# A change to a kernel

A Trainium2 kernel in Tile for eight cores. Each change is traced through the code before it is run; then its result is given, and at the end why.

## The inputs

From the reference program:

~~~python
D_MODEL = 1024
BATCH = 1
SEQ = 1024
DEPTH = 1
CHUNK = 64
D_MIX = D_MODEL
HEAD_DIM = 64
SGU_WIDTH = D_MIX // 4
SGU_HEADS = SGU_WIDTH // HEAD_DIM
SGU_BLOCK = 128
S5_WIDTH = D_MIX // 4
S5_GROUP = 16
S5_N_GROUPS = S5_WIDTH // S5_GROUP
S5_STATE = 64
S5_DT_MIN = 0.001
S5_DT_MAX = 0.1
ATTN_WIDTH = D_MIX // 2
ATTN_HEADS = ATTN_WIDTH // HEAD_DIM
BAND_CHUNKS = 9
BAND = BAND_CHUNKS * CHUNK
MAX_REL = 256
IN_COLS = 2 * SGU_WIDTH + S5_WIDTH + 3 * ATTN_WIDTH
OUT_NORM_GROUP = 64
N_EXPERT_GROUPS = 4
EXPERTS_PER_GROUP = 4
N_EXPERTS = N_EXPERT_GROUPS * EXPERTS_PER_GROUP
TOP_K = 2
D_EXPERT = D_MODEL // 4
EPS = 1e-6
NEG_INF = -1e30
kernel_name = "hybrid_chunk_causal_parallel_heads_hmoe"
~~~

The reference program's inputs, by name, type and shape, before any split over the cores:

~~~text
x: bfloat16 [1, 1024, 1024]
norm_mix: bfloat16 [1, 1024]
w_in: bfloat16 [1, 1024, 2304]
sgu_norm: bfloat16 [1, 256]
sgu_w: bfloat16 [1, 4, 128, 128]
sgu_b: bfloat16 [1, 4, 128]
s5_lambda_re: bfloat16 [1, 16, 64]
s5_lambda_im: bfloat16 [1, 16, 64]
s5_log_dt: bfloat16 [1, 16]
s5_b_re: bfloat16 [1, 16, 64, 16]
s5_b_im: bfloat16 [1, 16, 64, 16]
s5_c_re: bfloat16 [1, 16, 16, 64]
s5_c_im: bfloat16 [1, 16, 16, 64]
s5_d: bfloat16 [1, 256]
s5_glu_w: bfloat16 [1, 256, 256]
s5_glu_b: bfloat16 [1, 256]
q_norm: bfloat16 [1, 64]
k_norm: bfloat16 [1, 64]
rel_bias: bfloat16 [1, 8, 513]
out_norm: bfloat16 [1, 1024]
w_out: bfloat16 [1, 1024, 1024]
norm_ffn: bfloat16 [1, 1024]
router_group_w: bfloat16 [1, 1024, 4]
router_group_b: bfloat16 [1, 4]
router_expert_w: bfloat16 [1, 4, 1024, 4]
router_expert_b: bfloat16 [1, 4, 4]
w_gate: bfloat16 [1, 16, 1024, 256]
w_up: bfloat16 [1, 16, 1024, 256]
w_down: bfloat16 [1, 16, 256, 1024]
~~~

## The kernel

This version passes the check below. Parts that the changes do not touch are left out, as marked.

~~~python
import ml_dtypes
import numpy as np
import concourse.bass as bass
from concourse import mybir
from concourse.libnrt import CoreAddress, get_dma_mask_from_physical, logical_to_physical_core_id
G8 = [list(range(8))]
BF = mybir.dt.bfloat16
F16 = mybir.dt.float16
F32 = mybir.dt.float32
U32 = mybir.dt.uint32
A = mybir.AluOpType
ACT = mybir.ActivationFunctionType
X = mybir.AxisListType.X
EPS = 1e-6
CAP = 64
def input_shard_spec():
    c8 = ("core_a", "core_b", "hbm")
    s = {"rel_bias": (None, c8, None)}
    for k in ("s5_lambda_re", "s5_lambda_im"):
        s[k] = (None, c8, None)
    s["s5_log_dt"] = (None, c8)
    for k in ("s5_b_re", "s5_b_im", "s5_c_re", "s5_c_im"):
        s[k] = (None, c8, None, None)
    s["s5_d"] = (None, c8)
    return s
def _const_table():
    t = np.zeros((128, 1160), np.float32)
    i = np.arange(128)
    t[:, 0:128] = np.eye(128)
    t[:, 128:256] = np.eye(128)[::-1]
    t[:, 256:384] = (i[:, None] <= i[None, :])
    t[:, 384:640] = np.arange(256)[None, :]
    for e in range(4):
        t[e, 640 + 128 * e:640 + 128 * (e + 1)] = 1.0
    t[:, 1152:1156] = np.arange(4)[None, :] * 64.0 - 1.0
    t[:, 1156] = 1.0
    return t.astype(ml_dtypes.bfloat16)
def kernel(tc, ins, outs):
    nc = tc.nc
    out = outs[0]
    V, S, T, GP, SP = nc.vector, nc.scalar, nc.tensor, nc.gpsimd, nc.sync
    from contextlib import ExitStack
    with ExitStack() as es:
        E = mybir.EngineType
        es.enter_context(tc.manual_schedule(engines={E.SP, E.PE, E.DVE, E.Activation, E.Pool}))
        pool = es.enter_context(tc.tile_pool(name="sb", bufs=1))
        work = es.enter_context(tc.tile_pool(name="wk", bufs=2))
        psum = es.enter_context(tc.tile_pool(name="ps", bufs=1, space=bass.MemoryType.PSUM))
        def one(shape, dt, name="pone"):
            return psum.tile(shape, dt, name=name, tag="one", bufs=4)
        def big(shape, dt, name="pbig"):
            return psum.tile(shape, dt, name=name, tag="big", bufs=2)
        def sb(shape, dt, name, tag=None):
            return pool.tile(shape, dt, name=name, tag=tag or name)
        cst = sb([128, 1160], BF, "cst")
        ct = nc.inline_tensor(_const_table(), name="ctab")
        ident, J, UT, iota = cst[:, 0:128], cst[:, 128:256], cst[:, 256:384], cst[:, 384:640]
        goff = cst[:, 1152:1156]
        s5p = sb([128, 4], BF, "s5p")
        rows = sb([32, 128], BF, "rows")
        pid = SP.partition_id()
        xown = sb([128, 1024], BF, "xown")
        SP.dma_start(out=xown[:], in_=ins["x"][0, bass.ds(pid * 128, 128), :])
        S.dma_start(out=cst[:, 0:256], in_=ct[:, 0:256])
        S.dma_start(out=rows[0:8, :], in_=ins["norm_mix"][0].rearrange("(k p) -> k p", p=128))
        S.dma_start(out=rows[8:16, :], in_=ins["norm_ffn"][0].rearrange("(k p) -> k p", p=128))
        GP.dma_start(out=s5p[:, 0:1], in_=ins["s5_lambda_re"][0].rearrange("g p -> (g p)").unsqueeze(1))
        GP.dma_start(out=s5p[:, 1:2], in_=ins["s5_lambda_im"][0].rearrange("g p -> (g p)").unsqueeze(1))
        for g in range(2):
            GP.dma_start(out=s5p[64 * g:64 * g + 64, 2:3], in_=ins["s5_log_dt"][0, g:g + 1].partition_broadcast(64))
        crow = sb([128, 128], BF, "crow", "Pm")
        GP.dma_start(out=crow[:], in_=ct[:, 384:512])
        erow = sb([1, 1024], BF, "erow", "uv")
        GP.dma_start(out=erow[:, 0:384], in_=ins["rel_bias"][0, 0:1, 129:513])
# ... lines 75 to 79 left out
        def bcast_row(eng, name, ap, n):
            t = sb([128, n], BF, name)
            eng.dma_start(out=t[:], in_=ap.partition_broadcast(128))
            return t
# ... lines 84 to 91 left out
        def rsqrt_(ap):
            n = ap.free_size()
            GP.tensor_tensor(out=ap, in0=ap, in1=nhalf[:, 0:n].rearrange("p (a b) -> p a b", a=ap.shape[1])
                             if len(ap.shape) == 3 else nhalf[:, 0:n], op=A.pow)
# ... lines 96 to 103 left out
        for k in range(8):
            T.transpose(pt[:, k, :], xown[:, 128 * k:128 * (k + 1)], ident)
        S.activation(out=junk[:], in_=xown[:], func=ACT.Square, accum_out=xsf[:, 512:513])
        V.tensor_copy(out=xoT[:], in_=pt[:])
        with tc.collective(replica_groups=G8, shared_outs=[xgf[:]], sems=1) as cc:
# ... lines 109 to 115 left out
        edram = nc.dram_tensor("edram", [1, 1024], BF)
        H = sb([128, 640], BF, "H")
        eap = edram[:, :]
        V.tensor_copy(out=erow[:, 384:1024], in_=erow[:, 383:384].broadcast_to([1, 640]))
        GP.dma_start(out=edram[:, :], in_=erow[:])
# ... lines 121 to 130 left out
        gluw = sb([128, 2, 256], BF, "gluw")
        rb = sb([128, 20], BF, "rb")
        loads = []
        for q, nm_ in enumerate(("re", "im")):
# ... lines 135 to 147 left out
        loads += [
            (wown[:], ins["w_out"][0, bass.ds(pid * 128, 128), :]),
            (glub[:], ins["s5_glu_b"][0:1, :]),
            (gluw[:], ins["s5_glu_w"][0].rearrange("(k p) c -> p k c", p=128)),
            (cst[:, 256:1160], ct[:, 256:1160]),
            (rb[:, 0:4], ins["router_group_b"][0].partition_broadcast(128)),
            (rb[:, 4:20], ins["router_expert_b"][0].rearrange("g e -> (g e)").partition_broadcast(128)),
        ]
        def ld(n):
            for _ in range(n):
                if loads:
                    dst, src = loads.pop(0)
                    SP.dma_start(out=dst, in_=src, allow_slow_non_contiguous=True)
        wout = sb([128, 8, 1024], BF, "wout")
        paced = []
# ... lines 163 to 165 left out
        def weight(nm_, e, base):
            return ins[nm_][0, bass.ds(base + e, 1)].rearrange("o (k p) f -> p (o k) f", p=128)
# ... lines 168 to 179 left out
        def pace(eng, n=1):
            for _ in range(n):
                if paced:
                    dst, src = paced.pop(0)
                    eng.memset(dst[0:1, 0, 0:1], 0.0)
                    SP.dma_start(out=dst, in_=src)
        gT = sb([128, 16], F32, "gT")
        pg = one([128, 16], BF, "pg")
        T.transpose(pg[:], rows[0:16, :], ident[0:16, 0:16])
        V.tensor_copy(out=gT[:], in_=pg[:])
        xog = sb([128, 8, 128], F16, "xog", "late")
        PR = sb([128, 2, 9], F32, "PR")
        GP.memset(PR[:, 0, 0:1], 1.0)
        GP.memset(PR[:, 1, 0:1], 0.0)
        SE = sb([128, 2, 8, 2, 16], F32, "SE")
        OE = sb([128, 2, 9, 2, 16], F32, "OE")
        BE = sb([128, 2, 2, 16], F32, "BE")
# ... lines 197 to 201 left out
        TM = sb([128, 2, 4, 32], F32, "TM")
# ... lines 203 to 205 left out
        GP.tensor_tensor(out=xog[:], in0=xoT[:], in1=gT[:, 0:8].unsqueeze(2).broadcast_to([128, 8, 128]), op=A.mult)
        vown, rown = sb([128, 1], F32, "vown"), sb([128, 1], F32, "rown")
        rhalf = sb([128, 1], F32, "rhalf")
        GP.tensor_scalar(out=vown[:], in0=xsf[:, 512:513], scalar1=1.0 / 1024, scalar2=EPS, op0=A.mult, op1=A.add)
        GP.tensor_tensor(out=rown[:], in0=vown[:], in1=nhalf[:, 0:1], op=A.pow)
        GP.tensor_scalar(out=rhalf[:], in0=rown[:], scalar1=0.5, scalar2=None, op0=A.mult)
        vx = sb([128, 8], F32, "vx")
        rstd = sb([128, 8], F32, "rstd")
        GP.tensor_scalar(out=vx[:].unsqueeze(2), in0=xgf[:, :, 512:513], scalar1=1.0 / 1024, scalar2=EPS, op0=A.mult, op1=A.add)
        GP.tensor_tensor(out=rstd[:], in0=vx[:], in1=nhalf[:, 0:8], op=A.pow)
        pf = sb([128, 4], F32, "pf")
        V.tensor_copy(out=pf[:, 0:3], in_=s5p[:, 0:3])
        sc = sb([128, 24], F32, "sc")
        def c1(j):
            return sc[:, j:j + 1]
        RM = 12582912.0
        P1 = 6.28125
        P2 = float(2 * np.pi - 6.28125)
        LIM = 3.1415925
        S.activation(out=c1(0), in_=pf[:, 2:3], func=ACT.Exp)
        V.tensor_tensor(out=c1(1), in0=pf[:, 0:1], in1=c1(0), op=A.mult)
# ... lines 227 to 230 left out
        S.activation(out=c1(3), in_=c1(1), func=ACT.Exp)
        rdec = sb([128, 1], F32, "rdec")
        S.activation(out=rdec[:], in_=c1(1), func=ACT.Exp, scale=8.0)
        V.tensor_tensor(out=c1(4), in0=pf[:, 1:2], in1=c1(0), op=A.mult)
        V.tensor_copy(out=c1(16), in_=c1(4))
        V.tensor_scalar(out=c1(5), in0=c1(4), scalar1=float(np.pi / 2), scalar2=None, op0=A.add)
        V.tensor_scalar(out=sc[:, 13:15], in0=sc[:, 4:6], scalar1=float(1 / (2 * np.pi)), scalar2=RM, op0=A.mult, op1=A.add)
        V.tensor_scalar(out=sc[:, 13:15], in0=sc[:, 13:15], scalar1=-RM, scalar2=None, op0=A.add)
        V.scalar_tensor_tensor(out=sc[:, 4:6], in0=sc[:, 13:15], scalar=-P1, in1=sc[:, 4:6], op0=A.mult, op1=A.add)
        V.scalar_tensor_tensor(out=sc[:, 4:6], in0=sc[:, 13:15], scalar=-P2, in1=sc[:, 4:6], op0=A.mult, op1=A.add)
        V.tensor_scalar(out=sc[:, 4:6], in0=sc[:, 4:6], scalar1=-LIM, scalar2=LIM, op0=A.max, op1=A.min)
        S.activation(out=sc[:, 6:8], in_=sc[:, 4:6], func=ACT.Sin)
        for k in range(8):
# ... lines 244 to 246 left out
        V.scalar_tensor_tensor(out=qkg[:], in0=qg[:], scalar=0.125, in1=kg[:], op0=A.mult, op1=A.mult)
        V.tensor_tensor(out=c1(9), in0=pf[:, 0:1], in1=pf[:, 0:1], op=A.mult)
        V.scalar_tensor_tensor(out=c1(9), in0=pf[:, 1:2], scalar=pf[:, 1:2], in1=c1(9), op0=A.mult, op1=A.add)
        V.reciprocal(out=c1(9), in_=c1(9))
        V.tensor_scalar(out=c1(10), in0=pf[:, 1:2], scalar1=-1.0, scalar2=None, op0=A.mult)
        id16 = sb([128, 128], F16, "id16")
        V.tensor_copy(out=id16[:], in_=ident)
        idf = sb([128, 128], F32, "idf")
        V.tensor_copy(out=idf[:], in_=ident)
        V.tensor_tensor(out=PR[:, 0, 1:2], in0=c1(7), in1=c1(3), op=A.mult)
        V.tensor_tensor(out=PR[:, 1, 1:2], in0=c1(6), in1=c1(3), op=A.mult)
        ctmp = sb([128, 2, 16], F32, "ctmp")
        def cmul(dre, dim, are, aim, bre, bim, n):
            t = ctmp[:, 0, 0:n]
            u = ctmp[:, 1, 0:n]
            V.tensor_scalar(out=t, in0=aim, scalar1=bim, scalar2=-1.0, op0=A.mult, op1=A.mult)
            V.tensor_scalar(out=u, in0=aim, scalar1=bre, scalar2=None, op0=A.mult)
            V.scalar_tensor_tensor(out=dre, in0=are, scalar=bre, in1=t, op0=A.mult, op1=A.add)
            V.scalar_tensor_tensor(out=dim, in0=are, scalar=bim, in1=u, op0=A.mult, op1=A.add)
        V.tensor_scalar(out=c1(8), in0=PR[:, 0, 1:2], scalar1=-1.0, scalar2=None, op0=A.add)
        cmul(c1(11), c1(12), c1(8), PR[:, 1, 1:2], pf[:, 0:1], c1(10), 1)
        V.tensor_scalar(out=sc[:, 11:13], in0=sc[:, 11:13], scalar1=c1(9), scalar2=None, op0=A.mult)
# ... lines 269 to 275 left out
        def cexp(dst, pw, n, b, qs=(0, 1)):
            for q in qs:
                p0 = pw[:, q, :].unsqueeze(2).broadcast_to([128, n, 16])
                p1 = pw[:, 1 - q, :].unsqueeze(2).broadcast_to([128, n, 16])
                GP.tensor_tensor(out=t1[:, 0:n, :], in0=p0, in1=b[:, 0, :].unsqueeze(1).broadcast_to([128, n, 16]), op=A.mult)
                GP.tensor_tensor(out=t2[:, 0:n, :], in0=p1, in1=b[:, 1, :].unsqueeze(1).broadcast_to([128, n, 16]), op=A.mult)
                for g in range(2):
                    ps = slice(64 * g, 64 * g + 64)
                    GP.tensor_tensor(out=dst[ps, q, :, g, :], in0=t1[ps, 0:n, :], in1=t2[ps, 0:n, :],
                                     op=A.subtract if q == 0 else A.add)
# ... lines 286 to 288 left out
        def be():
            for g in range(2):
                ps = slice(64 * g, 64 * g + 64)
                GP.tensor_copy(out=BE[ps, 0, g, :], in_=Bb[ps, 0, :])
                GP.tensor_scalar(out=BE[ps, 1, g, :], in0=Bb[ps, 1, :], scalar1=-1.0, scalar2=None, op0=A.mult)
        qk = sb([128, 8, 384], F16, "qk")
        QKT = sb([128, 3, 1024], F16, "QKT")
# ... lines 296 to 298 left out
        def proj(b):
            z = one([128, 2, 224], F32, "z")
            for u in range(2):
                i = 2 * b + u
                for k in range(8):
                    lhsT = xg[:, i, 128 * k:128 * (k + 1)]
                    T.matmul(z[:, u, :], lhsT=lhsT, rhs=whi[:, k, :], start=(k == 0), stop=False)
                    T.matmul(z[:, u, 0:128], lhsT=lhsT, rhs=wlo[:, k, :], start=False, stop=(k == 7))
            z_[b] = z
        def projA(b):
            z = z_[b]
            sq = work.tile([128, 4, 64], F32, name="sq")
            S.activation(out=sq[:].rearrange("p (u h) d -> p u (h d)", u=2), in_=z[:, :, 0:128], func=ACT.Square)
            ss = work.tile([128, 4], F32, name="ss")
            V.tensor_reduce(out=ss[:], in_=sq[:], axis=X, op=A.add)
            ev = work.tile([128, 2], F32, name="ev")
            V.tensor_scalar(out=ev[:], in0=vx[:, 2 * b:2 * b + 2], scalar1=EPS, scalar2=None, op0=A.mult)
            rq = work.tile([128, 2, 2], F32, name="rq")
            V.scalar_tensor_tensor(out=rq[:], in0=ss[:].rearrange("p (u h) -> p u h", h=2), scalar=1.0 / 64,
                                   in1=ev[:].unsqueeze(2).broadcast_to([128, 2, 2]), op0=A.mult, op1=A.add)
            rsqrt_(rq[:])
            for u in range(2):
                i = 2 * b + u
                S.activation(out=zs[:, i, :], in_=z[:, u, 192:224], func=ACT.Copy, scale=rstd[:, i:i + 1])
                SP.dma_start(out=Uc[16 * i:16 * (i + 1), :, :], in_=zs[:, i, :])
                S.activation(out=Vt[:, i, 0:64], in_=z[:, u, 128:192], func=ACT.Copy, scale=rstd[:, i:i + 1])
            rq_[b] = rq
        def projB(b):
            rq = rq_[b]
            qn = work.tile([128, 2, 2, 64], F32, name="qn")
            V.tensor_tensor(out=qn[:], in0=z_[b][:, :, 0:128].rearrange("p u (h d) -> p u h d", d=64),
                            in1=rq[:].unsqueeze(3).broadcast_to([128, 2, 2, 64]), op=A.mult)
            V.tensor_tensor(out=qn[:, :, 0, :], in0=qn[:, :, 0, :], in1=qkg[:].unsqueeze(1).broadcast_to([128, 2, 64]), op=A.mult)
            dst = qk[:, 2 * b:2 * b + 2, :].rearrange("p u (a d) -> p u a d", d=64)
            V.tensor_copy(out=dst[:, :, 0, :], in_=qn[:, :, 0, :])
            V.tensor_copy(out=dst[:, :, 2:4, :], in_=qn[:, :, 1:2, :].broadcast_to([128, 2, 2, 64]))
            V.tensor_tensor(out=dst[:, :, 1, :], in0=qn[:, :, 0, :], in1=dst[:, :, 0, :], op=A.subtract)
            V.tensor_tensor(out=dst[:, :, 4:6, :], in0=qn[:, :, 1:2, :].broadcast_to([128, 2, 2, 64]),
                            in1=dst[:, :, 2:4, :], op=A.subtract)
        def projT(b):
            for u in range(2):
                i = 2 * b + u
                pq = one([128, 3, 128], F16, "pq")
                for a in range(3):
                    T.transpose(pq[:, a, :], qk[:, i, 128 * a:128 * (a + 1)], id16[:])
                S.copy(out=QKT[:, :, 128 * i:128 * (i + 1)], in_=pq[:])
        def oe():
            GP.tensor_scalar(out=OEn[:], in0=OE[:, 1, 1:9, :, :], scalar1=-1.0, scalar2=None, op0=A.mult)
        s5cf = sb([128, 2, 16], F32, "s5cf")
        OEn = sb([128, 8, 2, 16], F32, "OEn")
        CS = sb([128, 2, 128], F32, "CS")
        SN = sb([128, 2, 128], F32, "SN")
# ... lines 351 to 366 left out
        ST = sb([128, 2, 2, 128], F32, "ST")
        KT = sb([32, 8, 32], F32, "KT")
        s5df = sb([32, 1], F32, "s5df")
        U = sb([128, 2, 128], F32, "U")
        done, sent = [], []
        def s5_st():
            for q in range(2):
                pst = one([128, 2, 128], F32, "pst")
                for hf in range(2):
                    T.transpose(pst[:, hf, :], SE[:, q, 4 * hf:4 * hf + 4, :, :].rearrange("p s g h -> p (s g h)"), idf[:])
                S.copy(out=ST[:, q, :, :], in_=pst[:])
        def gen_s5():
# ... lines 379 to 410 left out
            for ht in range(2):
# ... lines 412 to 416 left out
                T.matmul(py[:, ht, :], lhsT=OEn[:, 4 * ht:4 * ht + 4].rearrange("p t g h -> p (t g h)"),
                         rhs=Hs[:, 1, 0:128], start=False, stop=True)
            yield
            pyf = py[:].rearrange("p a b -> p (a b)")
# ... lines 421 to 433 left out
            yield
            S.copy(out=ysend[:], in_=pyt[:].rearrange("p a (b c) -> p (a b) c", c=32))
            with tc.collective(replica_groups=G8, shared_outs=[yrecv[:]], sems=1) as cc:
                inc = cc.remote_dma_broadcast_einops(yrecv[:], ysend[:], remote_sem=cc.sems[0],
# ... lines 438 to 442 left out
        def gen_s5w():
# ... lines 444 to 447 left out
            yield
            S.copy(out=KT[:], in_=pk[:])
            yield
            V.scalar_tensor_tensor(out=KT[:, 0, :], in0=idf[0:32, 0:32], scalar=s5df[:], in1=KT[:, 0, :], op0=A.mult, op1=A.add)
# ... lines 452 to 457 left out
        def oe_(q):
            cexp(OE, PR, 9, s5cf, (q,))
# ... lines 460 to 465 left out
        def gen_norm(src, dst, gain, scale, nm):
            sq_ = sb([128, 4, 64], F32, nm + "sq", "gnsq")
            S.activation(out=sq_[:].rearrange("p g d -> p (g d)"), in_=src, func=ACT.Square)
            yield
            r_ = sb([128, 4], F32, nm + "r")
            V.tensor_reduce(out=r_[:], in_=sq_[:], axis=X, op=A.add)
            V.tensor_scalar(out=r_[:], in0=r_[:], scalar1=scale * scale / 64, scalar2=EPS, op0=A.mult, op1=A.add)
            rsqrt_(r_[:])
            og = sb([128, 256], F32, nm + "g", "gnsq")
            V.tensor_tensor(out=og[:], in0=src, in1=gain, op=A.mult)
            yield 1.6
# ... lines 477 to 485 left out
        def sgu_a():
            psg = one([128, 512], F32, "psg")
            for k in range(8):
                T.matmul(psg[:], lhsT=xog[:, k, :], rhs=wsgu[:, k, :], start=(k == 0), stop=(k == 7))
            psg_.append(psg)
        def gen_sgu_gelu():
# ... lines 492 to 502 left out
            yield 1.2
            gsq = sb([128, 256], F32, "gsq", "gnsq")
            S.activation(out=gsq[:], in_=uv[:, 256:512], func=ACT.Square, accum_out=vst[:, 0:1])
            yield 0.8
            yield from gen_sgu()
        def gen_sgu():
# ... lines 509 to 511 left out
            for h in range(4):
                T.transpose(pws[:, h, :], sguw[:, h, :], ident)
            yield
            S.copy(out=wsT[:], in_=pws[:])
            GP.memset(wsT[64:128, :, 0:64], 0.0)
            pb = one([128, 4], BF, "pb")
            T.transpose(pb[:], sgub_r[:], ident[0:4, 0:4])
            yield
            V.tensor_copy(out=sgb[:], in_=pb[:])
# ... lines 521 to 523 left out
            for h in range(4):
                T.matmul(pv[:, 64 * h:64 * (h + 1)], lhsT=wsT[:, h, :], rhs=vn[:, 64 * h:64 * (h + 1)], start=True, stop=True)
            yield
            for h in range(4):
# ... lines 528 to 533 left out
        def gen_ot(c):
            pot = one([128, 2, 128], F16, "pot")
            for k in range(2):
                T.transpose(pot[:, k, :], oall[:, 256 * c + 128 * k:256 * c + 128 * (k + 1)], id16[:])
            yield
            S.copy(out=oT[:, 2 * c:2 * c + 2, :], in_=pot[:])
        wrh = sb([128, 8, 20], BF, "wrh")
        wrl = sb([128, 8, 20], BF, "wrl")
# ... lines 542 to 546 left out
        def gen_fold():
# ... lines 548 to 553 left out
            for k in range(8):
                T.transpose(ptw[:, k, :], wown[:, 128 * k:128 * (k + 1)], ident)
            yield
            wT = sb([128, 8, 128], BF, "wT", "xg")
            S.copy(out=wT[:, 0:4], in_=ptw[:, 0:4])
            yield
            S.copy(out=wT[:, 4:8], in_=ptw[:, 4:8])
            yield
            pm = one([128, 20], F32, "pm")
            for k in range(8):
                T.matmul(pm[:], lhsT=wT[:, k, :], rhs=wrh[:, k, :], start=(k == 0), stop=False)
                T.matmul(pm[:], lhsT=wT[:, k, :], rhs=wrl[:, k, :], start=False, stop=(k == 7))
            yield
            V.tensor_copy(out=Ms[:], in_=pm[:])
# ... lines 568 to 576 left out
        def att_s(i):
            j0 = max(0, i - 4)
            nb = i - j0 + 1
            nk = nb * 128
            ps = big([128, 1024], F32, "psS")
            for c0 in range(0, nk, 512):
                c1_ = min(nk, c0 + 512)
                ks = slice(j0 * 128 + c0, j0 * 128 + c1_)
                T.matmul(ps[:, c0:c1_], lhsT=QKT[:, 0, 128 * i:128 * (i + 1)], rhs=QKT[:, 1, ks], start=True, stop=False)
                T.matmul(ps[:, c0:c1_], lhsT=QKT[:, 0, 128 * i:128 * (i + 1)], rhs=QKT[:, 2, ks], start=False, stop=False)
                for c in range(c0, c1_, 128):
                    b = 4 - (nb - 1) + c // 128
                    T.matmul(ps[:, c:c + 128], lhsT=H[:, 512 - 128 * b:640 - 128 * b], rhs=J, start=False, stop=(c + 128 == c1_))
            nm = work.tile([128, 1], F32, name="nm")
            V.tensor_reduce(out=nm[:], in_=ps[:, 0:nk], axis=X, op=A.max, negate=True)
            pe = work.tile([128, 640], F16, name="pe")
            S.activation(out=pe[:, 0:nk], in_=ps[:, 0:nk], func=ACT.Exp, bias=nm[:])
            pe_[i] = pe
        def att_o(i):
            half, u = divmod(i, 4)
            j0 = max(0, i - 4)
            nb = i - j0 + 1
            ppt = one([128, 5, 128], F16, "ppt")
            for c in range(nb):
                T.transpose(ppt[:, c, :], pe_[i][:, 128 * c:128 * (c + 1)], id16[:])
            PT = work.tile([128, 5, 128], F16, name="PT")
            if i % 2:
                S.copy(out=PT[:, 0:nb, :], in_=ppt[:, 0:nb, :])
            else:
                V.tensor_copy(out=PT[:, 0:nb, :], in_=ppt[:, 0:nb, :])
            PT_[i] = PT
        def att_v(i):
            half, u = divmod(i, 4)
            j0 = max(0, i - 4)
            nb = i - j0 + 1
            PT = PT_[i]
            if u == 0:
                po_[half] = one([128, 4, 65], F32, "po")
            for c in range(nb):
                T.matmul(po_[half][:, u, :], lhsT=PT[:, c, :], rhs=Vt[:, j0 + c, :], start=(c == 0), stop=(c == nb - 1))
# ... lines 617 to 620 left out
        def at_src(i, n):
            return of[:] if i == 0 else po_[i // 4][:, i % 4:i % 4 + n, :]
        def at_a(i, n):
            po = at_src(i, n)
            ss, ee = oss[:, 0, i:i + n], oss[:, 1, i:i + n]
            if n == 1:
                S.activation(out=osq[:, 3, :], in_=po[:, 0, 0:64], func=ACT.Square, accum_out=ss)
            else:
                S.activation(out=osq[:, 0:n, :], in_=po[:, :, 0:64], func=ACT.Square)
                V.tensor_reduce(out=ss, in_=osq[:, 0:n, :], axis=X, op=A.add)
            V.tensor_copy(out=el[:, 0:n], in_=po[:, :, 64])
            V.scalar_tensor_tensor(out=ee, in0=el[:, 0:n], scalar=EPS, in1=el[:, 0:n], op0=A.mult, op1=A.mult)
        def at_b(i, n):
            ss, ee = oss[:, 0, i:i + n], oss[:, 1, i:i + n]
            V.scalar_tensor_tensor(out=ss, in0=ss, scalar=1.0 / 64, in1=ee, op0=A.mult, op1=A.add)
            rsqrt_(ss)
        def at_c(i, n):
            po = at_src(i, n)
            for u in range(n):
                V.scalar_tensor_tensor(out=osend[:, i + u, :], in0=po[:, u, 0:64], scalar=oss[:, 0, i + u:i + u + 1],
                                       in1=ohead[:], op0=A.mult, op1=A.mult)
        yflat = yrecv[:].rearrange("p r c -> p (r c)")
        def gen_glu():
# ... lines 644 to 651 left out
            for k in range(2):
                T.matmul(pgl[:], lhsT=yT[:, k, :], rhs=gluw[:, k, :], start=(k == 0), stop=False)
            T.matmul(pgl[:], lhsT=UT[0:1, :], rhs=glub[:], start=False, stop=True)
            yield
            th = sb([128, 256], F32, "th")
# ... lines 657 to 664 left out
        for _ in range(16):
            T.matmul(warm[:], lhsT=ident, rhs=xown[:, 0:512], start=True, stop=True)
        ph_ = gen_phasors()
        ld(4)
# ... lines 669 to 677 left out
        for _ in ph_:
            pass
        S.activation(out=sc[0:1, 23:24], in_=nhalf[0:1, 0:1], func=ACT.Exp)
        pace(GP)
        cexp(SE, PRv, 8, Bb, (1,))
        GP.tensor_copy(out=s5cf[:], in_=s5c[:])
        oe_(0)
        projB(0)
        projT(0)
        proj(3)
        projA(2)
        GP.memset(H[0:64, 0:64], -1e30)
        GP.memset(H[64:128, 576:640], -1e30)
        oe_(1)
        projB(1)
        projA(3)
        ld(100)
        projT(1)
        oe()
        GP.tensor_copy(out=s5df[:], in_=s5d[:])
        s5, s5w, fold, sg_ = gen_s5(), gen_s5w(), gen_fold(), gen_sgu_gelu()
        pace(GP, 2)
        att_s(0)
        s5_st()
        att_s(1)
        projB(2)
        sgu_a()
        att_o(0)
        att_s(2)
        next(s5)
        next(s5)
        next(sg_)
        projT(2)
        next(s5)
        next(sg_)
        next(sg_)
        next(s5w)
        next(s5w)
        att_o(1)
        next(s5)
        next(s5w)
        next(sg_)
        next(fold)
        pace(GP, 2)
        att_s(3)
        next(s5)
        next(sg_)
        next(fold)
        att_v(0)
        next(fold)
        att_o(2)
        next(s5)
        next(s5w, None)
        next(sg_)
        next(fold)
        att_s(4)
        next(fold)
        projB(3)
        next(s5)
        next(s5)
        next(fold)
        pace(GP, 2)
        att_v(1)
        att_o(3)
        next(s5)
        next(s5)
        att_s(5)
        next(s5)
        next(s5)
        next(s5)
        glu = s5
        projT(3)
        next(sg_)
        att_v(2)
        att_o(4)
        next(sg_)
        att_s(6)
        att_v(3)
        V.tensor_copy(out=of[:], in_=po_[0][:])
        next(sg_)
        att_o(5)
        next(sg_)
        att_s(7)
        att_v(4)
        att_o(6)
        next(sg_)
        next(glu)
        next(glu)
        att_v(5)
        at_a(0, 4)
        att_o(7)
        at_b(0, 4)
        next(sg_)
        att_v(6)
        att_v(7)
        next(glu)
        at_a(7, 1)
        at_b(7, 1)
        next(glu)
        at_a(4, 3)
        at_b(4, 3)
        at_c(0, 4)
        next(sg_)
        next(glu)
        at_c(7, 1)
        x2p = [big([128, 512], F32, "x2p0"), big([128, 512], F32, "x2p1")]
        def own_part(ks, first=False):
            for n in range(2):
                cs = slice(512 * n, 512 * (n + 1))
                if first:
                    T.matmul(x2p[n][:], lhsT=ident, rhs=xown[:, cs], start=True, stop=False)
                for k in ks:
                    T.matmul(x2p[n][:], lhsT=oT[:, k, :], rhs=wout[:, k, cs], start=False, stop=False)
        orecv = sb([128, 8, 64], F16, "orecv")
        with tc.collective(replica_groups=G8, shared_outs=[orecv[:]], sems=1) as cc:
            at_c(4, 3)
            inc = cc.remote_dma_broadcast_einops(orecv[:], osend[:], remote_sem=cc.sems[0], rearrange="R p S f -> S p R f")
            next(sg_, None)
            next(glu)
            own_part((0, 1), True)
            for _ in glu:
                pass
            plg = one([128, 20], F32, "plg")
            for k in range(8):
                T.matmul(plg[:], lhsT=xoT[:, k, :], rhs=wrh[:, k, :], start=(k == 0), stop=False)
                T.matmul(plg[:], lhsT=xoT[:, k, :], rhs=wrl[:, k, :], start=False, stop=False)
            for _ in fold:
                pass
            own_part((2, 3))
            cc.wait_inc(cc.sems[0], inc, acquire=[orecv[:]])
        pace(GP, 20)
        oflat = orecv[:].rearrange("p r c -> p (r c)")
        pot2 = one([128, 4, 128], F16, "pot2")
        for k in range(4):
            T.transpose(pot2[:, k, :], oflat[:, 128 * k:128 * (k + 1)], id16[:])
        V.tensor_copy(out=oT[:, 4:8, :], in_=pot2[:])
        for n in range(2):
            cs = slice(512 * n, 512 * (n + 1))
            for k in range(4, 8):
                T.matmul(x2p[n][:], lhsT=oT[:, k, :], rhs=wout[:, k, cs], start=False, stop=(k == 7))
        for k in range(8):
            T.matmul(plg[:], lhsT=oT[:, k, :], rhs=Mh[:, k, :], start=False, stop=False)
            T.matmul(plg[:], lhsT=oT[:, k, :], rhs=Ml[:, k, :], start=False, stop=(k == 7))
        late = sb([128, 8192], BF, "late")
        x2 = late[:, 0:2048].bitcast(F32)
        ss2 = sb([128, 4], F32, "ss2")
        for n in range(2):
            cs = slice(512 * n, 512 * (n + 1))
            S.activation(out=x2[:, cs], in_=x2p[n][:], func=ACT.Square, accum_out=ss2[:, n:n + 1])
        V.tensor_tensor(out=ss2[:, 2:3], in0=ss2[:, 0:1], in1=ss2[:, 1:2], op=A.add)
        V.tensor_scalar(out=ss2[:, 3:4], in0=ss2[:, 2:3], scalar1=1.0 / 1024, scalar2=EPS, op0=A.mult, op1=A.add)
        rsqrt_(ss2[:, 3:4])
        r2 = ss2[:, 3:4]
        hb = sb([128, 1024], BF, "hb", "late2")
        for n in range(2):
            cs = slice(512 * n, 512 * (n + 1))
            S.activation(out=hb[:, cs], in_=x2p[n][:], func=ACT.Copy, scale=r2)
        lg = sb([128, 20], F32, "lg")
        V.scalar_tensor_tensor(out=lg[:], in0=plg[:], scalar=r2, in1=rb[:], op0=A.mult, op1=A.add)
        g8 = sb([128, 2, 8], F32, "g8")
        GP.memset(g8[:], -3e38)
        V.tensor_copy(out=g8[:, 0, 0:4], in_=lg[:, 0:4])
        mx = sb([128, 2, 8], F32, "mx")
        ix = sb([128, 2, 8], U32, "ix")
        ixf = sb([128, 2, 8], F32, "ixf")
        V.max(out=mx[:, 0, :], in_=g8[:, 0, :])
        V.max_index(out=ix[:, 0, :], in_max=mx[:, 0, :], in_values=g8[:, 0, :])
        V.tensor_copy(out=ixf[:, 0, :], in_=ix[:, 0, :])
        oh = sb([128, 4], BF, "oh")
        V.tensor_scalar(out=oh[:], in0=iota[:, 0:4], scalar1=ixf[:, 0, 0:1], scalar2=None, op0=A.is_equal)
        pc = one([128, 4], F32, "pc")
        T.matmul(pc[:], lhsT=UT, rhs=oh[:], start=True, stop=True)
        rt = sb([128, 16], F32, "rt")
        V.tensor_scalar(out=rt[:, 0:1], in0=mx[:, 0, 0:1], scalar1=-1.0, scalar2=None, op0=A.mult)
        S.activation(out=rt[:, 8:12], in_=lg[:, 0:4], func=ACT.Exp, bias=rt[:, 0:1], accum_out=rt[:, 1:2])
        et = sb([128, 4, 4], F32, "et")
        V.tensor_tensor(out=et[:], in0=lg[:, 4:20].rearrange("p (g e) -> p e g", e=4),
                        in1=oh[:].unsqueeze(1).broadcast_to([128, 4, 4]), op=A.mult)
        sl = sb([128, 2, 4], F32, "sl")
        over, sl = sl[:, 1, :], sl[:, 0, :]
        V.tensor_tensor(out=sl, in0=pc[:], in1=goff, op=A.add)
        V.tensor_scalar(out=over, in0=pc[:], scalar1=CAP + 0.5, scalar2=1024.0, op0=A.is_gt, op1=A.mult)
        V.tensor_reduce(out=g8[:, 1, 0:4], in_=et[:], axis=X, op=A.add)
        V.tensor_tensor(out=sl, in0=sl, in1=over, op=A.add)
        V.tensor_tensor(out=sl, in0=sl, in1=oh[:], op=A.mult)
        V.max(out=mx[:, 1, :], in_=g8[:, 1, :])
        slot = sb([128, 1], F32, "slot")
        V.tensor_reduce(out=slot[:], in_=sl, axis=X, op=A.add)
        V.max_index(out=ix[:, 1, :], in_max=mx[:, 1, :], in_values=g8[:, 1, :])
        Pm = sb([128, 256], BF, "Pm")
        V.tensor_scalar(out=Pm[:], in0=iota, scalar1=slot[:], scalar2=None, op0=A.is_equal)
        V.tensor_tensor(out=rt[:, 2:3], in0=mx[:, 1, 1:2], in1=mx[:, 1, 0:1], op=A.subtract)
        S.activation(out=rt[:, 3:4], in_=rt[:, 2:3], func=ACT.Exp)
        V.tensor_copy(out=ixf[:, 1, :], in_=ix[:, 1, :])
        hs = late[:, 4352:6656].rearrange("p (a b c) -> p a b c", a=8, b=9)
        GP.memset(hs[:, :, 8, :], 0.0)
        gt = sb([128, 2, 4], F32, "gt")
        gates = sb([128, 4], BF, "gates")
        chain = [
            lambda: (V.scalar_tensor_tensor(out=rt[:, 4:5], in0=rt[:, 3:4], scalar=1.0, in1=rt[:, 1:2], op0=A.add, op1=A.mult),
                     V.reciprocal(out=rt[:, 5:6], in_=rt[:, 4:5])),
            lambda: (V.tensor_tensor(out=rt[:, 6:7], in0=rt[:, 5:6], in1=rt[:, 3:4], op=A.mult),
                     V.tensor_scalar(out=gt[:, 0, :], in0=iota[:, 0:4], scalar1=ixf[:, 1, 0:1], scalar2=rt[:, 5:6],
                                     op0=A.is_equal, op1=A.mult)),
            lambda: (V.tensor_scalar(out=gt[:, 1, :], in0=iota[:, 0:4], scalar1=ixf[:, 1, 1:2], scalar2=rt[:, 6:7],
                                     op0=A.is_equal, op1=A.mult),
                     V.tensor_tensor(out=gates[:], in0=gt[:, 0, :], in1=gt[:, 1, :], op=A.add)),
            lambda: None,
        ]
        for d in range(4):
            for u in range(2):
                k = 2 * d + u
                ph = one([128, 8, 32], F32, "ph")
                T.matmul(ph[:].rearrange("p a b -> p (a b)"), lhsT=hb[:, 128 * k:128 * (k + 1)], rhs=Pm[:], start=True, stop=True)
                if u:
                    V.tensor_scalar(out=hs[:, :, k, :], in0=ph[:], scalar1=gT[:, 8 + k:9 + k], scalar2=None, op0=A.mult)
                else:
                    S.activation(out=hs[:, :, k, :], in_=ph[:], func=ACT.Copy, scale=gT[:, 8 + k:9 + k])
            chain[d]()
        pgs = one([4, 8, 32], F32, "pgs")
        T.matmul(pgs[:].rearrange("p a b -> p (a b)"), lhsT=gates[:], rhs=Pm[:], start=True, stop=True)
        V.tensor_copy(out=hs[0:4, :, 8, :], in_=pgs[:])
        hr = late[:, 2048:4352].rearrange("p (a b c) -> p a b c", a=8, b=9)
        with tc.collective(replica_groups=G8, shared_outs=[hr[:]], sems=1) as cc:
            inc = cc.remote_dma_broadcast_einops(hr[:], hs[:], remote_sem=cc.sems[0], rearrange="R p S d c -> S p R d c")
            cc.wait_inc(cc.sems[0], inc, acquire=[hr[:]])
        for n in range(2):
            V.tensor_copy(out=x2[:, 512 * n:512 * (n + 1)], in_=x2p[n][:])
        rank = sb([128, 1], F32, "rank")
        rk = sb([128, 4], F32, "rk")
        V.tensor_tensor(out=rk[:], in0=pc[:], in1=oh[:], op=A.mult)
        V.tensor_reduce(out=rank[:], in_=rk[:], axis=X, op=A.add)
        V.tensor_scalar(out=rank[:], in0=rank[:], scalar1=-float(CAP + 1), scalar2=None, op0=A.add)
        pcn = one([1, 4], F32, "pcn")
        T.matmul(pcn[:], lhsT=UT[:, 127:128], rhs=oh[:], start=True, stop=True)
        cn = sb([1, 2, 8], F32, "cn")
        GP.memset(cn[:], -1.0)
        V.tensor_copy(out=cn[:, 0, 0:4], in_=pcn[:])
        V.max(out=cn[:, 1, :], in_=cn[:, 0, :])
        cni = sb([1, 2, 8], U32, "cni")
        V.max_index(out=cni[:, 0, :], in_max=cn[:, 1, :], in_values=cn[:, 0, :])
        V.tensor_copy(out=cni[:, 1, 0:1], in_=cn[:, 1, 0:1])
        ppp = one([128, 2, 128], BF, "ppp")
        Pv = Pm[:].rearrange("p (s a c) -> p a s c", a=2, c=16)
        Pr = sb([128, 2, 8, 16], BF, "Pr")
        V.tensor_copy(out=Pr[:], in_=Pv)
        for a in range(2):
            T.transpose(ppp[:, a, :], Pr[:, a].rearrange("p s c -> p (s c)"), ident)
        PTm = sb([128, 2, 128], BF, "PTm")
        V.tensor_copy(out=PTm[:], in_=ppp[:])
        gbc = sb([128, 4, 256], BF, "gbc")
        HT = sb([128, 4, 2, 256], BF, "HT", "qk")
        for e in range(4):
            pgu = []
            for w in (wg[e], wu[e]):
                p_ = one([128, 2, 256], F32, "pgu")
                for f in range(2):
                    for k in range(8):
                        T.matmul(p_[:, f, :].rearrange("p (a r c) -> p a r c", a=2, c=16), lhsT=w[:, k, 128 * f:128 * (f + 1)],
                                 rhs=hr[:, :, k, :].rearrange("p r (a c) -> p a r c", a=2), start=(k == 0), stop=(k == 7))
                pgu.append(p_)
                if e == 0 and w is wg[0]:
                    pgb = big([128, 4, 256], F32, "pgb")
                    for u in range(4):
                        T.matmul(pgb[:, u, :].rearrange("p (a r c) -> p a r c", a=2, c=16), lhsT=cst[0:4, 640 + 128 * u:768 + 128 * u],
                                 rhs=hr[0:4, :, 8, :].rearrange("p r (a c) -> p a r c", a=2), start=True, stop=True)
                    V.tensor_copy(out=gbc[:], in_=pgb[:])
            sg = work.tile([128, 2, 256], BF, name="sg")
            S.activation(out=sg[:], in_=pgu[0][:], func=ACT.Silu)
            V.tensor_tensor(out=sg[:], in0=sg[:], in1=gbc[:, e, :].unsqueeze(1).broadcast_to([128, 2, 256]), op=A.mult)
            V.tensor_tensor(out=HT[:, e], in0=pgu[1][:], in1=sg[:], op=A.mult)
        ysA = sb([128, 2, 2, 512], BF, "ysA", "QKT")
        ybA = sb([128, 2, 2, 512], BF, "ybA", "whi")
        ys, yb = [ysA[:, 0], ysA[:, 1]], [ybA[:, 0], ybA[:, 1]]
        ev_ = [sb([128, 8, 512], BF, "every0", "xg"), sb([128, 8, 512], BF, "every1", "wsgu")]
        for n in range(2):
            GP.memset(ev_[n][:, 1:8, :], 0.0)
        def down(n):
            cs = slice(512 * n, 512 * (n + 1))
            for a in range(2):
                yp = one([128, 512], F32, "yp")
                for e in range(4):
                    for f in range(2):
                        T.matmul(yp[:], lhsT=HT[:, e, f, 128 * a:128 * (a + 1)], rhs=wd[e][:, f, cs],
                                 start=(e == 0 and f == 0), stop=(e == 3 and f == 1))
                if a:
                    S.copy(out=ys[n][:, a, :], in_=yp[:])
                else:
                    V.tensor_copy(out=ys[n][:, a, :], in_=yp[:])
# ... lines 967 to 970 left out
        def finish(n, cc, rest):
# ... lines 972 to 974 left out
            ev = ev_[n]
            V.tensor_tensor(out=ev[:, 0, :], in0=pfin[:], in1=x2[:, 512 * n:512 * (n + 1)], op=A.add)
            for arm in tc.SwitchCoreId([E.Pool, E.SP]):
                rank = arm.logical % 8
                phys = [logical_to_physical_core_id(arm.logical - rank + r, arm.node_id_4) for r in range(8)]
                masks = [get_dma_mask_from_physical(phys[r], phys[0]) for r in range(8)]
                if rank:
                    to = CoreAddress.from_physical(phys[0])
                    cc.remote_dma(ev[:, rank, :], ev[:, 0, :], remote_sem=cc.sems[n], pid=to.pnc,
                                  routing_id=to.rid, dma_engine_mask=masks[rank])
                else:
                    cc.wait_entry_barrier(synchronizes=[rest[n]])
                    cc.wait_inc(cc.sems[n], sum(m.bit_count() for m in masks[1:]), acquire=[rest[n]])
                    SP.dma_start(out=out[0, :, 512 * n:512 * (n + 1)].rearrange("(r p) f -> p r f", p=128), in_=ev[:])
        def overflow():
            most = nc.values_load(cni[:, 1, 0:1], engines=(E.SP, E.PE, E.DVE, E.Activation), min_val=0, max_val=128)
            with tc.If(most > CAP):
# ... lines 992 to 995 left out
                for e in range(4):
                    SP.dma_start(out=wd[e][:], in_=weight("w_down", e, gx * 4))
                Po = Pm[:, 0:CAP]
                V.tensor_scalar(out=Po, in0=iota[:, 0:CAP], scalar1=rank[:], scalar2=None, op0=A.is_equal)
                ho = hs[:].rearrange("p a b c -> p (a b c)")
                for k in range(8):
                    ph = one([128, CAP], F32, "pho")
                    T.matmul(ph[:], lhsT=hb[:, 128 * k:128 * (k + 1)], rhs=Po, start=True, stop=True)
                    V.tensor_scalar(out=ho[:, CAP * k:CAP * (k + 1)], in0=ph[:], scalar1=gT[:, 8 + k:9 + k], scalar2=None, op0=A.mult)
                pgo = one([4, CAP], F32, "pgo")
                T.matmul(pgo[:], lhsT=gates[:], rhs=Po, start=True, stop=True)
                go = ho[0:4, CAP * 8:CAP * 9]
                V.tensor_copy(out=go, in_=pgo[:])
                pto = one([CAP, 128], BF, "pto")
                T.transpose(pto[:], Po, ident)
                PTo = ho[0:CAP, CAP * 9:CAP * 9 + 128]
                V.tensor_copy(out=PTo, in_=pto[:])
                for e in range(4):
                    pgb = one([128, CAP], F32, "pgbo")
                    T.matmul(pgb[:], lhsT=cst[0:4, 640 + 128 * e:768 + 128 * e], rhs=go, start=True, stop=True)
                    gv = gbc[:, 0, 0:CAP]
                    V.tensor_copy(out=gv, in_=pgb[:])
                    pgu = []
                    for w in (wg[e], wu[e]):
                        p_ = one([128, 2, CAP], F32, "pguo")
                        for f in range(2):
                            for k in range(8):
                                T.matmul(p_[:, f, :], lhsT=w[:, k, 128 * f:128 * (f + 1)], rhs=ho[:, CAP * k:CAP * (k + 1)],
                                         start=(k == 0), stop=(k == 7))
                        pgu.append(p_)
                    sg = work.tile([128, 2, 256], BF, name="sg")
                    S.activation(out=sg[:, :, 0:CAP], in_=pgu[0][:], func=ACT.Silu)
                    V.tensor_tensor(out=sg[:, :, 0:CAP], in0=sg[:, :, 0:CAP], in1=gv.unsqueeze(1).broadcast_to([128, 2, CAP]), op=A.mult)
                    V.tensor_tensor(out=HT[:, e, :, 0:CAP], in0=pgu[1][:], in1=sg[:, :, 0:CAP], op=A.mult)
                yo = hb[0:CAP, :]
                for n in range(2):
                    cs = slice(512 * n, 512 * (n + 1))
                    yp = one([CAP, 512], F32, "ypo")
                    for e in range(4):
                        for f in range(2):
                            T.matmul(yp[:], lhsT=HT[:, e, f, 0:CAP], rhs=wd[e][:, f, cs], start=(e == 0 and f == 0), stop=(e == 3 and f == 1))
                    S.copy(out=yo[:, cs], in_=yp[:])
                for n in range(2):
                    cs = slice(512 * n, 512 * (n + 1))
                    px_ = one([128, 512], F32, "pxo")
                    T.matmul(px_[:], lhsT=PTo, rhs=yo[:, cs], start=True, stop=True)
                    V.tensor_tensor(out=x2[:, cs], in0=x2[:, cs], in1=px_[:], op=A.add)
        down(0)
        down(1)
        overflow()
        rest = [ev_[n][:, 1:8, :] for n in range(2)]
        with tc.collective(replica_groups=G8, shared_outs=rest, sems=2, alternate_barrier_sems=True) as cc:
            finish(0, cc, rest)
            finish(1, cc, rest)
~~~

## The check

Each version is built for the chip and then run in the instruction-level simulator with its race detector on. The run must end, and the outputs must be finite and agree with the reference within bounds. A version can fail by a data race, a semaphore race, a deadlock, NaN or inf, wrong values, a read of memory that it has not written, or a refusal by the build. The simulator fills memory that was never written with NaN and refuses most reads of bytes that still belong to an earlier tile. Tile gives a tile its slot at its first write; tiles of one tag take their slots in the order in which the code first writes them, while other ready work may be reordered; a deadlock over slots is found when the kernel is built.

## Change 1, to the kernel above

~~~diff
--- before.py
+++ after.py
@@ -29,11 +29,10 @@
     t[:, 0:128] = np.eye(128)
     t[:, 128:256] = np.eye(128)[::-1]
     t[:, 256:384] = (i[:, None] <= i[None, :])
-    t[:, 384:640] = np.arange(256)[None, :]
+    t[:, 384:644] = np.arange(260)[None, :]
     for e in range(4):
-        t[e, 640 + 128 * e:640 + 128 * (e + 1)] = 1.0
-    t[:, 1152:1156] = np.arange(4)[None, :] * 64.0 - 1.0
-    t[:, 1156] = 1.0
+        t[e, 644 + 128 * e:644 + 128 * (e + 1)] = 1.0
+    t[:, 1156:1160] = np.arange(4)[None, :] * 64.0
     return t.astype(ml_dtypes.bfloat16)
 def kernel(tc, ins, outs):
     nc = tc.nc
@@ -55,7 +54,7 @@
         cst = sb([128, 1160], BF, "cst")
         ct = nc.inline_tensor(_const_table(), name="ctab")
         ident, J, UT, iota = cst[:, 0:128], cst[:, 128:256], cst[:, 256:384], cst[:, 384:640]
-        goff = cst[:, 1152:1156]
+        iota1, goff = cst[:, 385:641], cst[:, 1156:1160]
         s5p = sb([128, 4], BF, "s5p")
         rows = sb([32, 128], BF, "rows")
         pid = SP.partition_id()
@@ -688,6 +687,10 @@
         projA(2)
         GP.memset(H[0:64, 0:64], -1e30)
         GP.memset(H[64:128, 576:640], -1e30)
+        lg = sb([128, 24], F32, "lg")
+        g8 = sb([128, 8], F32, "g8")
+        GP.memset(lg[:, 4:8], -3e38)
+        GP.memset(g8[:, 4:8], -3e38)
         oe_(1)
         projB(1)
         projA(3)
@@ -732,10 +735,11 @@
         next(fold)
         att_s(4)
         next(fold)
+        next(sg_)
+        next(fold)
+        next(s5)
         projB(3)
         next(s5)
-        next(s5)
-        next(fold)
         pace(GP, 2)
         att_v(1)
         att_o(3)
@@ -747,7 +751,6 @@
         next(s5)
         glu = s5
         projT(3)
-        next(sg_)
         att_v(2)
         att_o(4)
         next(sg_)
@@ -794,16 +797,21 @@
             inc = cc.remote_dma_broadcast_einops(orecv[:], osend[:], remote_sem=cc.sems[0], rearrange="R p S f -> S p R f")
             next(sg_, None)
             next(glu)
-            own_part((0, 1), True)
-            for _ in glu:
-                pass
             plg = one([128, 20], F32, "plg")
             for k in range(8):
                 T.matmul(plg[:], lhsT=xoT[:, k, :], rhs=wrh[:, k, :], start=(k == 0), stop=False)
                 T.matmul(plg[:], lhsT=xoT[:, k, :], rhs=wrl[:, k, :], start=False, stop=False)
+            own_part((), True)
+            warm2 = one([128, 512], F32, "warm2")
+            for _ in range(5):
+                T.matmul(warm2[:], lhsT=ident, rhs=xown[:, 0:512], start=True, stop=True)
+            own_part((0, 1))
+            for _ in range(3):
+                T.matmul(warm2[:], lhsT=ident, rhs=xown[:, 0:512], start=True, stop=True)
+            for _ in glu:
+                pass
             for _ in fold:
                 pass
-            own_part((2, 3))
             cc.wait_inc(cc.sems[0], inc, acquire=[orecv[:]])
         pace(GP, 20)
         oflat = orecv[:].rearrange("p r c -> p (r c)")
@@ -811,6 +819,9 @@
         for k in range(4):
             T.transpose(pot2[:, k, :], oflat[:, 128 * k:128 * (k + 1)], id16[:])
         V.tensor_copy(out=oT[:, 4:8, :], in_=pot2[:])
+        own_part((2, 3))
+        pc = one([128, 2, 4], F32, "pc")
+        T.matmul(pc[:, 1, :], lhsT=UT[0:1, :], rhs=goff[0:1, :], start=True, stop=False)
         for n in range(2):
             cs = slice(512 * n, 512 * (n + 1))
             for k in range(4, 8):
@@ -832,40 +843,33 @@
         for n in range(2):
             cs = slice(512 * n, 512 * (n + 1))
             S.activation(out=hb[:, cs], in_=x2p[n][:], func=ACT.Copy, scale=r2)
-        lg = sb([128, 20], F32, "lg")
-        V.scalar_tensor_tensor(out=lg[:], in0=plg[:], scalar=r2, in1=rb[:], op0=A.mult, op1=A.add)
-        g8 = sb([128, 2, 8], F32, "g8")
-        GP.memset(g8[:], -3e38)
-        V.tensor_copy(out=g8[:, 0, 0:4], in_=lg[:, 0:4])
+        V.scalar_tensor_tensor(out=lg[:, 0:4], in0=plg[:, 0:4], scalar=r2, in1=rb[:, 0:4], op0=A.mult, op1=A.add)
         mx = sb([128, 2, 8], F32, "mx")
         ix = sb([128, 2, 8], U32, "ix")
         ixf = sb([128, 2, 8], F32, "ixf")
-        V.max(out=mx[:, 0, :], in_=g8[:, 0, :])
-        V.max_index(out=ix[:, 0, :], in_max=mx[:, 0, :], in_values=g8[:, 0, :])
+        V.max(out=mx[:, 0, :], in_=lg[:, 0:8])
+        V.max_index(out=ix[:, 0, :], in_max=mx[:, 0, :], in_values=lg[:, 0:8])
+        V.scalar_tensor_tensor(out=lg[:, 8:24], in0=plg[:, 4:20], scalar=r2, in1=rb[:, 4:20], op0=A.mult, op1=A.add)
         V.tensor_copy(out=ixf[:, 0, :], in_=ix[:, 0, :])
         oh = sb([128, 4], BF, "oh")
         V.tensor_scalar(out=oh[:], in0=iota[:, 0:4], scalar1=ixf[:, 0, 0:1], scalar2=None, op0=A.is_equal)
-        pc = one([128, 4], F32, "pc")
-        T.matmul(pc[:], lhsT=UT, rhs=oh[:], start=True, stop=True)
+        T.matmul(pc[:, 0, :], lhsT=UT, rhs=oh[:], start=True, stop=True)
+        T.matmul(pc[:, 1, :], lhsT=UT, rhs=oh[:], start=False, stop=True)
         rt = sb([128, 16], F32, "rt")
         V.tensor_scalar(out=rt[:, 0:1], in0=mx[:, 0, 0:1], scalar1=-1.0, scalar2=None, op0=A.mult)
         S.activation(out=rt[:, 8:12], in_=lg[:, 0:4], func=ACT.Exp, bias=rt[:, 0:1], accum_out=rt[:, 1:2])
         et = sb([128, 4, 4], F32, "et")
-        V.tensor_tensor(out=et[:], in0=lg[:, 4:20].rearrange("p (g e) -> p e g", e=4),
+        V.tensor_tensor(out=et[:], in0=lg[:, 8:24].rearrange("p (g e) -> p e g", e=4),
                         in1=oh[:].unsqueeze(1).broadcast_to([128, 4, 4]), op=A.mult)
-        sl = sb([128, 2, 4], F32, "sl")
-        over, sl = sl[:, 1, :], sl[:, 0, :]
-        V.tensor_tensor(out=sl, in0=pc[:], in1=goff, op=A.add)
-        V.tensor_scalar(out=over, in0=pc[:], scalar1=CAP + 0.5, scalar2=1024.0, op0=A.is_gt, op1=A.mult)
-        V.tensor_reduce(out=g8[:, 1, 0:4], in_=et[:], axis=X, op=A.add)
-        V.tensor_tensor(out=sl, in0=sl, in1=over, op=A.add)
-        V.tensor_tensor(out=sl, in0=sl, in1=oh[:], op=A.mult)
-        V.max(out=mx[:, 1, :], in_=g8[:, 1, :])
+        sl = sb([128, 4], F32, "sl")
         slot = sb([128, 1], F32, "slot")
-        V.tensor_reduce(out=slot[:], in_=sl, axis=X, op=A.add)
-        V.max_index(out=ix[:, 1, :], in_max=mx[:, 1, :], in_values=g8[:, 1, :])
+        V.scalar_tensor_tensor(out=sl[:], in0=pc[:, 0, :], scalar=CAP + 0.5, in1=pc[:, 1, :], op0=A.is_le, op1=A.mult)
+        V.tensor_reduce(out=g8[:, 0:4], in_=et[:], axis=X, op=A.add)
+        V.scalar_tensor_tensor(out=sl[:], in0=sl[:], scalar=1.0, in1=oh[:], op0=A.mult, op1=A.mult, accum_out=slot[:])
+        V.max(out=mx[:, 1, :], in_=g8[:])
         Pm = sb([128, 256], BF, "Pm")
-        V.tensor_scalar(out=Pm[:], in0=iota, scalar1=slot[:], scalar2=None, op0=A.is_equal)
+        V.tensor_scalar(out=Pm[:], in0=iota1, scalar1=slot[:], scalar2=None, op0=A.is_equal)
+        V.max_index(out=ix[:, 1, :], in_max=mx[:, 1, :], in_values=g8[:])
         V.tensor_tensor(out=rt[:, 2:3], in0=mx[:, 1, 1:2], in1=mx[:, 1, 0:1], op=A.subtract)
         S.activation(out=rt[:, 3:4], in_=rt[:, 2:3], func=ACT.Exp)
         V.tensor_copy(out=ixf[:, 1, :], in_=ix[:, 1, :])
@@ -889,7 +893,7 @@
                 k = 2 * d + u
                 ph = one([128, 8, 32], F32, "ph")
                 T.matmul(ph[:].rearrange("p a b -> p (a b)"), lhsT=hb[:, 128 * k:128 * (k + 1)], rhs=Pm[:], start=True, stop=True)
-                if u:
+                if u and k < 7:
                     V.tensor_scalar(out=hs[:, :, k, :], in0=ph[:], scalar1=gT[:, 8 + k:9 + k], scalar2=None, op0=A.mult)
                 else:
                     S.activation(out=hs[:, :, k, :], in_=ph[:], func=ACT.Copy, scale=gT[:, 8 + k:9 + k])
@@ -902,10 +906,10 @@
             inc = cc.remote_dma_broadcast_einops(hr[:], hs[:], remote_sem=cc.sems[0], rearrange="R p S d c -> S p R d c")
             cc.wait_inc(cc.sems[0], inc, acquire=[hr[:]])
         for n in range(2):
-            V.tensor_copy(out=x2[:, 512 * n:512 * (n + 1)], in_=x2p[n][:])
+            S.copy(out=x2[:, 512 * n:512 * (n + 1)], in_=x2p[n][:])
         rank = sb([128, 1], F32, "rank")
         rk = sb([128, 4], F32, "rk")
-        V.tensor_tensor(out=rk[:], in0=pc[:], in1=oh[:], op=A.mult)
+        V.tensor_tensor(out=rk[:], in0=pc[:, 0, :], in1=oh[:], op=A.mult)
         V.tensor_reduce(out=rank[:], in_=rk[:], axis=X, op=A.add)
         V.tensor_scalar(out=rank[:], in0=rank[:], scalar1=-float(CAP + 1), scalar2=None, op0=A.add)
         pcn = one([1, 4], F32, "pcn")
@@ -939,7 +943,7 @@
                 if e == 0 and w is wg[0]:
                     pgb = big([128, 4, 256], F32, "pgb")
                     for u in range(4):
-                        T.matmul(pgb[:, u, :].rearrange("p (a r c) -> p a r c", a=2, c=16), lhsT=cst[0:4, 640 + 128 * u:768 + 128 * u],
+                        T.matmul(pgb[:, u, :].rearrange("p (a r c) -> p a r c", a=2, c=16), lhsT=cst[0:4, 644 + 128 * u:772 + 128 * u],
                                  rhs=hr[0:4, :, 8, :].rearrange("p r (a c) -> p a r c", a=2), start=True, stop=True)
                     V.tensor_copy(out=gbc[:], in_=pgb[:])
             sg = work.tile([128, 2, 256], BF, name="sg")
@@ -1012,7 +1016,7 @@
                 V.tensor_copy(out=PTo, in_=pto[:])
                 for e in range(4):
                     pgb = one([128, CAP], F32, "pgbo")
-                    T.matmul(pgb[:], lhsT=cst[0:4, 640 + 128 * e:768 + 128 * e], rhs=go, start=True, stop=True)
+                    T.matmul(pgb[:], lhsT=cst[0:4, 644 + 128 * e:772 + 128 * e], rhs=go, start=True, stop=True)
                     gv = gbc[:, 0, 0:CAP]
                     V.tensor_copy(out=gv, in_=pgb[:])
                     pgu = []
~~~

### Trace

1. Hunks in order, without judgement.
 - Table: iota widened to columns 384:644, expert rows moved to 644:1156, goff now 0, 64, 128, 192 at 1156:1160, ones column 1156 dropped.
 - Views: `iota1 = cst[:, 385:641]`, `goff = cst[:, 1156:1160]`.
 - `lg` [128,24] and `g8` [128,8] are allocated early, with Pool memsets of columns 4:8.
 - One `next` each of sg_, fold and s5 is moved ahead of `projB(3)`.
 - Collective body: plg goes first, then `own_part((), True)`, five `warm2` matmuls, `own_part((0, 1))`, three more, then the drains.
 - `own_part((2, 3))` moves after the oT copy; `pc` becomes [128,2,4] in tag "one", with a goff matmul.
 - Router: `lg` split in two writes, slot computed by two scalar_tensor_tensor calls, Pm from `iota1`.
 - `hs` column k=7 goes to Activation; the x2 copies go to Activation; rk reads `pc[:, 0, :]`; `pgb` lhsT uses 644/772 in both places.

2. Table arithmetic. Four expert rows occupy 644 to 644+512 = 1156, and goff takes 1156:1160, the last four columns of a 1160-wide table. `iota1` holds 1..256; 256 is exact in bf16, while 257..259 are beyond what it views. `lhsT=cst[0:4, 644 + 128 * u:772 + 128 * u]` for u=0 gives 644:772 and for u=3 gives 1028:1156, so both readers match the moved rows. `crow` takes ct[:, 384:512], unchanged as 0..127. Whether an omitted line reads old column 1156 cannot be seen; no printed line does.

3. Do the early tiles leave bytes unwritten? `GP.memset(lg[:, 4:8], -3e38)` covers 4:8, the first scalar_tensor_tensor writes 0:4, and the second writes 8:24 before `et` reads 8:24. `V.max(... in_=lg[:, 0:8])` therefore sees eight written values. `g8` is covered by its memset on 4:8 and the reduce into 0:4. That closes it, with Tile ordering Pool against Vector.

4. Generator moves. For sg_, one `next` is added before `projB(3)` and one removed after `projT(3)`; fold has one added and one removed; s5 had two after `projB(3)` and now has one on each side. Totals are unchanged. The bodies of these generators are partly left out, so their exact occupancy of the four "one" slots at the new points cannot be traced; no verdict rests on it.

5. Collective body. x2p[n] are two separate "big" tiles, each one 2 KiB bank. `own_part((), True)` issues only the identity matmul with start=True, then (0,1), later (2,3), then k=4..7 with stop at 7. Each bank has exactly one start, so the sum is intact. Does own_part((2,3)) read oT[:, 2:4] before it is written? Both `for _ in glu` and the oT[:, 4:8] copy are traced before it. `warm2` is written and never read; its slot is free after the last matmul. plg remains live across this, and pc joins it; two other slots remain for pot2 and the ph tiles, and plg's last reader, the second lg write, comes before any ph.

6. The pc bank. The tile is 2×4 fp32 = 32 bytes per partition, so both halves lie in one bank, and every matmul writes 128 partitions, meaning all four quadrants. In program order on TensorE:
 - `T.matmul(pc[:, 1, :], lhsT=UT[0:1, :], rhs=goff[0:1, :], start=True, stop=False)`: UT row 0 is all ones, so columns 4:8 hold 0, 64, 128, 192 and their written bits are set.
 - `T.matmul(pc[:, 0, :], lhsT=UT, rhs=oh[:], start=True, stop=True)`.
 - `T.matmul(pc[:, 1, :], lhsT=UT, rhs=oh[:], start=False, stop=True)`.
 Question: does the second start disturb the open group in columns 4:8? The Trainium skill's PSUM page states that a first_mm matmul clears the written bits of the whole 2 KiB bank over the quadrants it writes, whichever bytes it names, leaving data alone. After matmul two, bits are set for columns 0:4 only and clear for 4:8. Matmul three, without start, meets clear bits and overwrites. The same page names this case: the first group's next matmul replaces its partial sum, with no error. So pc[:, 1, :] ends as the bare running count, without 64g. Matmuls complete in program order, so no schedule avoids this.

7. Consequence with numbers. Intended slot for the first token of group 2 is 128 + 1 = 129; computed is 1. The first tokens of groups 0, 1, 3 also get 1. `Pm = (iota1 == slot)` then places tokens of up to four groups in the same column within 1..64, and columns 65..256 stay empty. `ph = hb.T @ Pm` sums unrelated tokens into one slot, gates are summed in `pgs`, and slots belonging to the other groups' experts receive zeros. All values are finite, but the routed expert contribution is wrong for nearly every token. Nothing later repairs it: `PTm` is the transpose of the same Pm.

8. Operands of the slot instruction: `V.scalar_tensor_tensor(out=sl[:], in0=pc[:, 0, :], scalar=CAP + 0.5, in1=pc[:, 1, :], ...)`. Both tensor inputs are in PSUM. The PSUM page allows one PSUM tensor input per VectorE instruction; with two, trn2 reads the second as zeros and reports no error. On the chip that makes sl zero, slot zero, Pm all zero, and the expert output vanishes: wrong again, and finite. Whether the builder checks this operand pair is not stated. The old code had `in0=pc[:]` with in1=goff in SBUF, and goff has now moved into PSUM, so this limit is newly met.

9. Remaining formula, had pc been right: `(pc0 <= 64.5) * pc1`, masked by oh and summed into slot, gives 64g + rank for rank ≤ 64 and 0 for overflow, and 0 matches nothing in 1..256. The design is sound; it fails on the bank bits. rk reads pc[:, 0, :], whose single start-and-stop matmul is intact, so rank and overflow counts stay right.

10. Other moves. `S.copy` of x2p into x2 reads PSUM on Activation, which is legal, and x2's earlier Square output is written by the same engine under Tile ordering. With `u and k < 7`, k=7 goes to Activation with a per-partition scale, the form already used for even k. Both close.

11. Weighing. On a chip the lost group offset in step 6 is certain on every schedule and ends in finite, wrong values. The double PSUM operand of step 8 gives the same kind of failure unless the builder refuses it first, which no printed rule establishes. The forecast is that the build goes through, the run ends, and the output disagrees with the reference.

Verdict before the run: it gives wrong values (chance of passing: 7 in 100).

### Result

The version was refused by the build.

~~~text
AssertionError: scalar_tensor_tensor: in0 and in1 cannot both be in PSUM; an instruction reads at most one non-scalar input from PSUM (copy one to SBUF first)
~~~

## Trying a fix

Step 8 found it: the message's in0 and in1 are pc[:, 0, :] and pc[:, 1, :] of the first sl instruction. The repair must separate them; oh[:] is in SBUF and the products commute. Step 6's fault needs the pc[:, 1, :] group closed before the second start.

~~~diff
--- before.py
+++ after.py
@@ -854,6 +854,6 @@
         oh = sb([128, 4], BF, "oh")
         V.tensor_scalar(out=oh[:], in0=iota[:, 0:4], scalar1=ixf[:, 0, 0:1], scalar2=None, op0=A.is_equal)
+        T.matmul(pc[:, 1, :], lhsT=UT, rhs=oh[:], start=False, stop=True)
         T.matmul(pc[:, 0, :], lhsT=UT, rhs=oh[:], start=True, stop=True)
-        T.matmul(pc[:, 1, :], lhsT=UT, rhs=oh[:], start=False, stop=True)
         rt = sb([128, 16], F32, "rt")
         V.tensor_scalar(out=rt[:, 0:1], in0=mx[:, 0, 0:1], scalar1=-1.0, scalar2=None, op0=A.mult)
@@ -864,7 +864,7 @@
         sl = sb([128, 4], F32, "sl")
         slot = sb([128, 1], F32, "slot")
-        V.scalar_tensor_tensor(out=sl[:], in0=pc[:, 0, :], scalar=CAP + 0.5, in1=pc[:, 1, :], op0=A.is_le, op1=A.mult)
+        V.scalar_tensor_tensor(out=sl[:], in0=pc[:, 0, :], scalar=CAP + 0.5, in1=oh[:], op0=A.is_le, op1=A.mult)
         V.tensor_reduce(out=g8[:, 0:4], in_=et[:], axis=X, op=A.add)
-        V.scalar_tensor_tensor(out=sl[:], in0=sl[:], scalar=1.0, in1=oh[:], op0=A.mult, op1=A.mult, accum_out=slot[:])
+        V.scalar_tensor_tensor(out=sl[:], in0=sl[:], scalar=1.0, in1=pc[:, 1, :], op0=A.mult, op1=A.mult, accum_out=slot[:])
         V.max(out=mx[:, 1, :], in_=g8[:])
         Pm = sb([128, 256], BF, "Pm")
~~~

Each instruction now takes one PSUM input, and the masked product still sums to 64g + rank. The swapped matmuls add the count onto goff while its bits are set; the later start clears bits, not data. The patch adds no tile. The build stopped before reaching accum_out on scalar_tensor_tensor, and slots at the moved generator steps rest on left-out lines. Those two risks remain, but a pass is more likely. Chance of passing: 82 in 100.

The patched version passed the check.

The run confirms that the build accepts one PSUM input per instruction, `accum_out` included, and that the values agree with the reference; the patched version was not run on a chip. The patch cures the fault. It keeps the early `goff` matmul and the rest of the change; besides the exchanged `in1` operands, the running count in `pc[:, 0, :]` now comes after the one in `pc[:, 1, :]`. The matmul swap was not tested alone, so the run does not prove that it was needed.

## Why change 1 failed

A VectorE instruction may take at most one tensor input from PSUM, by the Trainium skill's page "PSUM — Partial Sum Buffer", and the build enforces this for `scalar_tensor_tensor`.

In the kernel before the change the offset add was `in0=pc[:], in1=goff`, with `goff` a slice of the SBUF tile `cst`, and the overflow test read `pc[:]` alone. Moving the offset into PSUM through a matmul removed that protection.

On a chip. The build refuses this version, so no program exists and nothing reaches a chip.

The trace in hindsight. Step 8 quoted the very line and the limit of one PSUM input, then left open whether the build enforces it. Step 11 ranked it under step 6 because "no printed rule establishes" a refusal. The check names a refusal by the build among the ways to fail, and a refusal comes before any value is computed, so step 8 should have been ranked above step 6. Step 11's forecast that the build goes through and the run ends was false, and so was the verdict of wrong values.

Step 6's finding stands by the PSUM page, but no run tested it: the build stopped first, and the patched version completes the `pc[:, 1, :]` group before the second start, which then clears bits and leaves the data alone.

Step 9's arithmetic holds. The patched version computes the same product with the `oh` mask taken first. Its closing words, that the design is sound and fails on the bank bits, were false: even with `pc` right, the pair of PSUM inputs in step 8 made the first `sl` instruction one that the build refuses.

To carry over. When a change moves a VectorE operand from SBUF into a PSUM tile, check the memory of every other tensor input of that instruction; two from PSUM are refused by the build here, before any wrong value can appear.
